# A change to a kernel

A Trainium2 kernel in raw Bass for eight cores. Each change is traced through the code before it is run; then its result is given, and at the end why.

## The inputs

From the reference program:

~~~python
D_MODEL = 1024
BATCH = 16
SEQ = 4096
DEPTH = 2
MOBA_HEADS = 8
MOBA_HEAD_DIM = D_MODEL // 16
MOBA_WIDTH = MOBA_HEADS * MOBA_HEAD_DIM
MOBA_BLOCK = 256
MOBA_TOP_BLOCKS = 3
MOBA_QUERY_BLOCK = 128
ROPE_THETA = 500000.0
ROPE_DIM = MOBA_HEAD_DIM // 4
GLA_HEADS = 4
GLA_KEY_DIM = D_MODEL // 8
GLA_VAL_DIM = D_MODEL // 8
GLA_K_WIDTH = GLA_HEADS * GLA_KEY_DIM
GLA_V_WIDTH = GLA_HEADS * GLA_VAL_DIM
GLA_GATE_RANK = 16
GLA_GATE_TAU = 16.0
GLA_CHUNK = 64
N_BRANCHES = 2
IN_SPLITS = (MOBA_WIDTH, MOBA_WIDTH, MOBA_WIDTH, GLA_K_WIDTH, GLA_K_WIDTH, GLA_V_WIDTH, GLA_V_WIDTH, GLA_GATE_RANK, D_MODEL, D_MODEL)
IN_COLS = 3 * MOBA_WIDTH + 2 * GLA_K_WIDTH + 2 * GLA_V_WIDTH + GLA_GATE_RANK + N_BRANCHES * D_MODEL
FFN_DIM = 7 * D_MODEL // 2
N_EXPERTS = 8
TOP_K = 2
EXPERT_DIM = 7 * D_MODEL // 2
MOE_TOKEN_BLOCK = 1024
N_DENSE_LAYERS = (DEPTH + 1) // 2
N_MOE_LAYERS = DEPTH // 2
DEEPNORM_ALPHA = (2 * DEPTH) ** 0.25
DEEPNORM_BETA = (8 * DEPTH) ** -0.25
def setup_inputs(seed: int = 0) -> dict:
    key = jax.random.key(seed)
    ks = jax.random.split(key, 20)
    def nrm(k, shape, scale):
        return jax.random.normal(k, shape, jnp.float32) * scale
    return {
        "x": nrm(ks[0], (BATCH, SEQ, D_MODEL), 1.0),
        "w_in": nrm(ks[1], (DEPTH, D_MODEL, IN_COLS), D_MODEL ** -0.5),
        "w_gla_gate_up": nrm(ks[2], (DEPTH, GLA_GATE_RANK, GLA_K_WIDTH), GLA_GATE_RANK ** -0.5),
        "b_gla_gate": nrm(ks[3], (DEPTH, GLA_K_WIDTH), 0.1),
        "gla_norm_g": 1.0 + nrm(ks[4], (DEPTH, GLA_V_WIDTH), 0.02),
        "w_branch_a": nrm(ks[5], (DEPTH, MOBA_WIDTH, D_MODEL), MOBA_WIDTH ** -0.5 * DEEPNORM_BETA),
        "w_branch_b": nrm(ks[6], (DEPTH, GLA_V_WIDTH, D_MODEL), GLA_V_WIDTH ** -0.5 * DEEPNORM_BETA),
        "w_out": nrm(ks[7], (DEPTH, D_MODEL, D_MODEL), D_MODEL ** -0.5 * DEEPNORM_BETA),
        "ln_mix_g": 1.0 + nrm(ks[8], (DEPTH, D_MODEL), 0.02),
        "ln_mix_b": nrm(ks[9], (DEPTH, D_MODEL), 0.02),
        "ffn_w_gate": nrm(ks[10], (N_DENSE_LAYERS, D_MODEL, FFN_DIM), D_MODEL ** -0.5),
        "ffn_w_up": nrm(ks[11], (N_DENSE_LAYERS, D_MODEL, FFN_DIM), D_MODEL ** -0.5),
        "ffn_w_down": nrm(ks[12], (N_DENSE_LAYERS, FFN_DIM, D_MODEL), FFN_DIM ** -0.5 * DEEPNORM_BETA),
        "moe_w_router": nrm(ks[13], (N_MOE_LAYERS, D_MODEL, N_EXPERTS), D_MODEL ** -0.5),
        "moe_w_gate": nrm(ks[14], (N_MOE_LAYERS, N_EXPERTS, D_MODEL, EXPERT_DIM), D_MODEL ** -0.5),
        "moe_w_up": nrm(ks[15], (N_MOE_LAYERS, N_EXPERTS, D_MODEL, EXPERT_DIM), D_MODEL ** -0.5),
        "moe_w_down": nrm(ks[16], (N_MOE_LAYERS, N_EXPERTS, EXPERT_DIM, D_MODEL), EXPERT_DIM ** -0.5 * DEEPNORM_BETA),
        "ln_ffn_g": 1.0 + nrm(ks[17], (DEPTH, D_MODEL), 0.02),
        "ln_ffn_b": nrm(ks[18], (DEPTH, D_MODEL), 0.02),
    }
~~~

## The kernel

This version passes the check below. Parts that the changes do not touch are left out, as marked.

~~~python
import math
from contextlib import ExitStack
import numpy as np
import concourse.bass as bass
import concourse.mybir as mybir
from concourse.bass_utils import run_bass_kernel_spmd
F32 = mybir.dt.float32
BF16 = mybir.dt.bfloat16
I32 = mybir.dt.int32
AF = mybir.ActivationFunctionType
ALU = mybir.AluOpType
AX = mybir.AxisListType
D = 1024
DEPTH = 2
MH, MD = 8, 64
MBLK = 256
GH, GK = 4, 128
FF = 3584
NE = 8
# ... lines 20 to 22 left out
G = 512
NEG = -240000.0
# ... lines 25 to 55 left out
class Sched:
# ... lines 57 to 59 left out
        self.ops = {e: [] for e in ENGS}
        self.nsem = 0
        self.all_res = []
        self.live_streams = []
        self.free_streams = {"pool": [], "sp": []}
    def res(self, name):
        r = Res(name)
        self.all_res.append(r)
        return r
    def _newsem(self, name):
        self.nsem += 1
        return self.stack.enter_context(self.nc.semaphore(f"{name[:40]}_{self.nsem}"))
# ... lines 72 to 99 left out
    def op(self, eng, fn, reads=(), writes=()):
# ... lines 101 to 105 left out
        st = Stream(name)
        st.sem = self._newsem(name[:48])
        return st
    def dma(self, q, out, in_, reads=(), writes=(), sres=None, load=True, stream=None, fn=None):
        o = Op(q, fn if fn is not None else (lambda e: e.dma_start(out=out, in_=in_)))
        o.is_dma = True
        st = stream if stream is not None else (sres.stream_w if load else sres.stream_r)
        if stream is None and (st is None or st.count >= DMA_EPOCH or st.q != q):
            fl = self.free_streams[q]
            while fl and fl[-1].count >= DMA_EPOCH - 64:
                fl.pop()
            if fl:
                st = fl.pop()
            else:
                st = Stream(sres.name + ("_w" if load else "_r"))
                st.sem = self._newsem(st.name[:48])
                st.q = q
            self.live_streams.append(st)
            if load:
                sres.stream_w = st
            else:
                sres.stream_r = st
        st.count += 1
        o.stream = st
        o.dval = st.count * 16
        self._collect(o, reads, writes)
# ... lines 132 to 138 stand in the diff
            self.op(e, lambda e_: e_.drain(), reads=(), writes=allr)
        for r in allr:
            r.stream_w = None
            r.stream_r = None
        for st in self.live_streams:
            self.free_streams[st.q].append(st)
        self.live_streams = []
    def emit(self, final_tokens=()):
        nc = self.nc
        esems = {}
        for e in ENGS:
            cnt = 0
            ep = 0
            for o in self.ops[e]:
# ... lines 153 to 160 left out
                if (e, ep) not in esems:
                    esems[(e, ep)] = self._newsem(f"s_{e}_{ep}")
# ... lines 163 to 202 left out
def block_table():
    tab = {}
    n = 0
    def add(key):
        nonlocal n
        tab[key] = n
        n += 1
    for l in range(DEPTH):
        for name, _ in INP:
# ... lines 212 to 232 left out
    def __init__(self, S=4096, NSEQ=2, layers=(0, 1), do_mix=True, do_ffn=True, dbg=False, parts="AB", skip=()):
        self.S = S
        self.NSEQ = NSEQ
        self.T = S * NSEQ
        self.layers = layers
        self.do_mix = do_mix
        self.do_ffn = do_ffn
        self.dbg = dbg
        self.parts = parts
        self.sparse = True
        self.skip = set(skip)
def build_program(cfg):
    S_, NSEQ, T = cfg.S, cfg.NSEQ, cfg.T
    NG = S_ // G
    NTS = S_ // 128
    NBK = S_ // MBLK
    nc = bass.Bass("TRN2", target_bir_lowering=False)
    def din(name, shape, dt=F32):
        return nc.dram_tensor(name, list(shape), dt, kind="ExternalInput").ap()
# ... lines 252 to 294 left out
    wsc_d = nc.dram_tensor("wsc", [BASE_M, 128, 4096], BF16, kind="Internal").ap()
# ... lines 296 to 299 left out
    wsc = _W()
    x1s = nc.dram_tensor("x1s", [T, D], F32, kind="Internal").ap()
    xs1 = nc.dram_tensor("xs1", [T, D], F32, kind="Internal").ap()
    yas = nc.dram_tensor("yas", [T // G, 128, 4, G], BF16, kind="Internal").ap()
    xts = nc.dram_tensor("xts", [T // G, 128, 8, G], BF16, kind="Internal").ap()
# ... lines 305 to 307 left out
    if cfg.dbg:
        NGT = T // G
        for nm, shp in (("ya", [NGT, 128, 4, 512]), ("ybT", [NGT, 128, 4, G]), ("yaT", [NGT, 128, 4, G]), ("QT", [NGT, 128, MH, G]),
                        ("mT", [NGT, 128, 8, G]), ("BT", [NGT, 16, MH, G])):
            dbg_t[nm] = nc.dram_tensor("dbg_" + nm, shp, BF16, kind="ExternalOutput").ap()
    with ExitStack() as top:
        S = Sched(nc, top)
        r_wsc = [S.res(f"wsc{i}") for i in range(NBLKS)]
        r_x1s = [S.res(f"x1s{i}") for i in range(T // G)]
        r_xs1 = [S.res(f"xs1{i}") for i in range(T // G)]
        r_yas = [S.res(f"yas{i}") for i in range(T // G)]
# ... lines 319 to 329 stand in the diff
            b = tab[key]
            if view == "c8":
                dst = wsc[b].rearrange("p (c n) -> p c n", c=8)
                s = src.rearrange("(c p) n -> p c n", p=128)
            elif view == "c4":
                dst = wsc[b].rearrange("p (c n) -> p c n", c=4)
                s = src.rearrange("(c p) n -> p c n", p=128)
            elif view == "d":
                for half in range(2):
                    dst = wsc[b][:, half * 2048:(half + 1) * 2048].rearrange("p (c n) -> p c n", c=4)
                    s = src[:, half * 512:(half + 1) * 512].rearrange("(c p) n -> p c n", p=128)
                    pre["ops"].append(S.dma("pool", dst, s, writes=[r_wsc[b]] if half else [], sres=r_wsc[b], load=True, stream=pre["st"]))
                return
            elif view == "lg":
                dst = wsc[b][:, 0:128].rearrange("p (c n) -> p c n", c=8)
                s = src.rearrange("(c p) n -> p c n", p=128)
            pre["ops"].append(S.dma("pool", dst, s, writes=[r_wsc[b]], sres=r_wsc[b], load=True, stream=pre["st"]))
        def prepass_layer(l):
# ... lines 348 to 374 stand in the diff
            return st.enter_context(nc.sbuf_tensor(f"{name}_{sbn['n']}", list(shape), dt))
        psb = [top.enter_context(nc.psum_tensor(f"ps{i}", [128, 512], F32)) for i in range(8)]
        r_ps = [S.res(f"ps{i}") for i in range(8)]
        identb = sb(top, "identb", [128, 128], BF16)
        r_ident = S.res("ident")
        S.dma("pool", identb[:], c_ident, writes=[r_ident], sres=r_ident)
        lgR = sb(top, "lgR", [128, T // 128, NE], F32)
# ... lines 382 to 408 left out
        def MM(out, lhsT, rhs, start, stop, R, W, **kw):
            S.op("pe", lambda e: e.matmul(out, lhsT=lhsT, rhs=rhs, start=start, stop=stop, **kw), reads=R, writes=W)
        def TR(out, in_, ident, R, W):
            S.op("pe", lambda e: e.transpose(out=out, in_=in_, identity=ident), reads=R, writes=W)
        def ACT(out, in_, func, R, W, **kw):
            S.op("act", lambda e: e.activation(out=out, in_=in_, func=func, **kw), reads=R, writes=W)
        def V(eng, meth, R, W, **kw):
            S.op(eng, lambda e: getattr(e, meth)(**kw), reads=R, writes=W)
# ... lines 417 to 434 left out
            ACT(stt[:, ks, 14], stt[:, ks, 14], AF.Sqrt, [r_st], [r_st])
        def ln_coef(stt, r_st, ks):
            V("dve", "reciprocal", [r_st], [r_st], out=stt[:, ks, 14], in_=stt[:, ks, 14])
            V("dve", "scalar_tensor_tensor", [r_st], [r_st], out=stt[:, ks, 15], in0=stt[:, ks, 12], scalar=-1.0, in1=stt[:, ks, 14],
              op0=ALU.mult, op1=ALU.mult)
        def ln_apply(x, r_x, stt, r_st, k, gb, bb, r_gb, out, r_out):
# ... lines 441 to 448 stand in the diff
            def cload(st, name, shape, dt, src, q="pool"):
                t = sb(st, name, shape, dt)
                r = S.res(name)
                S.dma(q, t[:], src, reads=[r_ident], writes=[r], sres=r)
                return t, r
            with ExitStack() as st:
              if "A" in cfg.parts:
                  wqkv = []
                  for name in ("qm", "km", "vm"):
                      off = dict(INP)[name]
                      wqkv.append(cload(st, "w_" + name, [128, 8, 512], BF16, w_in[l][:, off:off + 512].rearrange("(c p) n -> p c n", p=128)))
                  cc, r_cc = cload(st, "cc", [128, NTS, 16], F32, c_cc.rearrange("(t p) k -> p t k", p=128), q="sp")
                  ss, r_ss = cload(st, "ss", [128, NTS, 16], F32, c_ss.rearrange("(t p) k -> p t k", p=128), q="sp")
                  cmb, r_cmb = cload(st, "cmb", [128, 128], BF16, c_cmb[0][:, 0:128])
                  onesb = sb(st, "onesb", [128, 1], BF16)
                  r_ones = S.res("onesb")
                  V("pool", "memset", [], [r_ones], ap=onesb[:], constant=1.0)
                  KT = sb(st, "KT", [80, MH, S_], BF16)
                  r_KT = [S.res(f"KT{g}") for g in range(NG)]
# ... lines 468 to 470 left out
                  for h in range(1, MH):
                      rr = S.res(f"oh{h}")
                      S.dma("sp", KT[64:80, h, :], KT[64:80, 0, :], reads=[r_oh], writes=[rr], sres=rr)
                      r_ohc.append(rr)
                  VA = sb(st, "VA", [128, NTS, 4, 192], BF16)
                  r_VA = [S.res(f"VA{g}") for g in range(NG)]
                  for g in range(NG):
                      V("pool", "memset", [], [r_VA[g]], ap=VA[:, g * 4:(g + 1) * 4, :, 64:128], constant=1.0)
                  kmT = sb(st, "kmT", [80, MH, 16], BF16)
                  r_kmT = S.res("kmT")
                  xf = [sb(st, f"xf{i}", [128, D], F32) for i in range(2)]
                  r_xf = [S.res(f"xf{i}") for i in range(2)]
                  xb = [sb(st, f"xb{i}", [128, D], BF16) for i in range(2)]
# ... lines 484 to 493 stand in the diff
                  for i in range(2):
                      V("dve", "memset", [], r_QTs[i] + r_BTs[i], ap=QTs[i][64:80, :, :], constant=0.0)
                  gsb = sb(st, "gsb", [128, 3, 128], F32)
# ... lines 497 to 504 stand in the diff
                  r_rp = S.res("rp")
# ... lines 506 to 593 stand in the diff
                          for h in range(MH):
                              MM(pg[:, h * 16:(h + 1) * 16], QTb[:, h, t * 128:(t + 1) * 128], kmT[:, h, :], True, True,
                                 [r_QTb[t], r_BTb[t], r_kmT], [r_ps[pgi]])
                          g0 = gsb[:, 0, :]
                          g1 = gsb[:, 1, :]
                          e1 = gsb[:, 2, :]
                          V("dve", "tensor_tensor", [r_ps[pgi], r_pmt], [r_gsb], out=g0, in0=pg, in1=pmt[:, bb_, 0, :], op=ALU.mult)
                          V("dve", "tensor_tensor", [r_gsb, r_pmt], [r_gsb], out=g0, in0=g0, in1=pmt[:, bb_, 1, :], op=ALU.add)
                          g03 = g0.rearrange("p (h j) -> p h j", h=MH)
                          g13 = g1.rearrange("p (h j) -> p h j", h=MH)
                          e13 = e1.rearrange("p (h j) -> p h j", h=MH)
                          src3 = g03
                          for k in range(3):
                              V("dve", "tensor_reduce", [r_gsb], [r_gm], out=gm[:, k, :], in_=src3, axis=AX.X, op=ALU.max)
                              if k == 2:
                                  break
                              mb = gm[:, k, :].unsqueeze(2).broadcast_to([128, MH, 16])
                              V("dve", "tensor_tensor", [r_gsb, r_gm], [r_gsb], out=e13, in0=src3, in1=mb, op=ALU.is_ge)
                              V("dve", "scalar_tensor_tensor", [r_gsb], [r_gsb], out=g13, in0=e13, scalar=-BIG, in1=src3,
                                op0=ALU.mult, op1=ALU.add)
                              src3 = g13
                          mb = gm[:, 2, :].unsqueeze(2).broadcast_to([128, MH, 16])
# ... lines 616 to 636 stand in the diff
                          n = G - q0
                          si = PST[ring["st"] % len(PST)]
                          ring["st"] += 1
                          MM(psb[si][:, 0:n], KT[:, h, c * 128:(c + 1) * 128], QTb[:, h, q0:G], True, gk != g,
                             [r_KT[gk], r_oh] + r_ohc + r_QB, [r_ps[si]])
                          if gk == g:
                              MM(psb[si][:, 0:128], identb[:], cmb[:], False, True, [r_ident, r_cmb], [r_ps[si]])
                          pi = ring["pt"] % NPT
                          ring["pt"] += 1
                          ACT(PT[pi][:, 0:n], psb[si][:, 0:n], AF.Exp, [r_ps[si]], [r_PT[pi]], scale=1.0 / 8.0)
                          slots[(h, c)] = (pi, q0, n)
                      def emit_pv(h, c):
                          gk = c // 4
                          hh, pr = h % 2, h // 2
                          PACC = PACCS[hh]
                          acc = psb[PACC]
                          pi, q0, n = slots.pop((h, c))
                          MM(acc[:, q0:G], VA[:, c, pr, hh * 64:hh * 64 + 128], PT[pi][:, 0:n], c == 0, c == nch - 1,
# ... lines 655 to 663 stand in the diff
                          if pre is not None:
# ... lines 665 to 690 stand in the diff
                  set_ring(st, 6)
                  uu, r_uu = cload(st, "uu_B", [128, 128], F32, c_u)
                  tri, r_tri = cload(st, "tri_B", [128, 128], F32, c_tri)
                  lnm_g, r_lng = cload(st, "lnm_g_B", [128, D], F32, ln_mg[l].partition_broadcast(128))
                  lnm_b, r_lnb = cload(st, "lnm_b_B", [128, D], F32, ln_mb[l].partition_broadcast(128))
                  gnt, r_gnt = cload(st, "gnt_B", [128, 512], F32, gn_g[l].partition_broadcast(128))
                  wupa = sb(st, "wupa_B", [32, 512], BF16)
                  r_wupa = S.res("wupa")
                  V("pool", "memset", [], [r_wupa], ap=wupa[:], constant=0.0)
# ... lines 700 to 708 left out
                  xT = sb(st, "xT_B", [128, 8, G], BF16)
                  r_xT = S.res("xT")
                  yaT = sb(st, "yaTb_B", [128, 4, G], BF16)
                  r_yaT = S.res("yaTb")
# ... lines 713 to 755 left out
                  ring = {"big": 0, "x": 0, "ln": 0}
                  pbigB = [0, 1, 2, 4, 5]
                  def nbig():
                      i = pbigB[ring["big"] % len(pbigB)]
                      ring["big"] += 1
                      return i
                  for s in range(NSEQ):
                      V("pool", "memset", [], [r_stf[0]], ap=stf[:], constant=0.0)
                      V("pool", "memset", [], [r_stb[0]], ap=stb[:], constant=0.0)
                      for g in range(NG):
                          tok0 = s * S_ + g * G
# ... lines 767 to 770 left out
                          def proj_tm(key, consume):
                              wv, rw = wload((l, key), "c8")
# ... lines 773 to 778 left out
                          wv, rw = wload((l, "lg"), "lg")
# ... lines 780 to 870 left out
                          for half in range(2):
                              ga_v, rga = wload((l, f"ga{half}"), "c8")
                              gb_v, rgb = wload((l, f"gb{half}"), "c8")
                              for mm_ in range(4):
# ... lines 875 to 884 left out
                                  V("dve", "tensor_tensor", [r_ps[pi], r_sg[0]], [r_sg[0]], out=sg[:, 0, :], in0=psb[pi][:], in1=sg[:, 0, :], op=ALU.mult)
                                  pi = nbig()
                                  for c in range(8):
                                      MM(psb[pi][:], gb_v[:, c, cs], xT[:, c, :], c == 0, c == 7, [r_xT, rgb], [r_ps[pi]])
                                  ACT(sg[:, 1, :], psb[pi][:], AF.Sigmoid, [r_ps[pi]], [r_sg[1]])
                                  pi = nbig()
                                  for c in range(4):
                                      MM(psb[pi][:], wb_v[:, c, ms], ybT[:, c, :], c == 0, c == 3, [r_ybT, rwb], [r_ps[pi]])
                                  V("dve", "tensor_tensor", [r_ps[pi], r_sg[1]], [r_sg[1]], out=sg[:, 1, :], in0=psb[pi][:], in1=sg[:, 1, :], op=ALU.mult)
                                  V("dve", "tensor_tensor", [r_sg[0], r_sg[1]], [r_mT], out=mT[:, m, :], in0=sg[:, 0, :], in1=sg[:, 1, :], op=ALU.add)
# ... lines 895 to 900 stand in the diff
                              i = ring["ln"] % 2
                              ring["ln"] += 1
                              r0 = tok0 + t * 128
                              S.dma("pool", tin[i][:], x_src[r0:r0 + 128, :], reads=[r_xsrc[gi]], writes=[r_tin[i]], sres=r_tin[i])
                              for half, (wv_, rw_) in enumerate(((wo_v0, rwo0), (wo_v1, rwo1))):
                                  pi = nbig()
                                  for c in range(8):
                                      MM(psb[pi][:], mT[:, c, t * 128:(t + 1) * 128], wv_[:, c, :], c == 0, c == 7, [r_mT, rw_], [r_ps[pi]])
# ... lines 909 to 918 left out
        def phase_ffn(l, dst, r_dst, is_final):
            NGRPS = T // G
            with ExitStack() as st:
# ... lines 922 to 927 left out
                xf = [[sb(st, f"fxf{i}_{t}", [128, D], F32) for t in range(4)] for i in range(2)]
                r_xf = [[S.res(f"fxf{i}_{t}") for t in range(4)] for i in range(2)]
                xb = [sb(st, f"fxb{i}", [128, D], BF16) for i in range(2)]
                r_xb = [S.res(f"fxb{i}") for i in range(2)]
                xT = [sb(st, f"fxT{i}", [128, 8, G], BF16) for i in range(2)]
# ... lines 933 to 941 left out
                ring = {"big": 0, "sg": 0, "yo": 0}
                PTR = 7
                def nbig():
                    i = ring["big"] % 7
                    ring["big"] += 1
                    return i
                def load_x(gi):
                    for t in range(4):
                        r0 = gi * G + t * 128
                        S.dma("sp", xf[gi % 2][t][:], x1s[r0:r0 + 128, :], reads=[r_x1s[gi]], writes=[r_xf[gi % 2][t]], sres=r_xf[gi % 2][t])
                def cast_x(gi, t):
                    V("pool", "tensor_copy", [r_xf[gi % 2][t]], [r_xb[t % 2]], out=xb[t % 2][:], in_=xf[gi % 2][t][:])
                def trans_x(gi, t):
                    ptr = psb[PTR][:].bitcast(BF16).rearrange("p (c n) -> p c n", c=8)
                    for c in range(8):
                        TR(ptr[:, c, :], xb[t % 2][:, c * 128:(c + 1) * 128], identb[:], [r_xb[t % 2], r_ident], [r_ps[PTR]])
                    V("dve", "tensor_copy", [r_ps[PTR]], [r_xT[gi % 2][t]], out=xT[gi % 2][:, :, t * 128:(t + 1) * 128], in_=ptr)
# ... lines 959 to 964 left out
                def norm(gi):
# ... lines 966 to 968 left out
                    for t in range(4):
                        i = ring["yo"] % 2
                        ring["yo"] += 1
                        r0 = gi * G + t * 128
# ... lines 973 to 1028 left out
        def phase_moe(l, dst, r_dst, is_final):
# ... lines 1030 to 1036 left out
            with ExitStack() as so:
# ... lines 1038 to 1045 left out
                with ExitStack() as st:
                    R = S.res("route")
# ... lines 1048 to 1080 left out
                    L = lgR[:]
# ... lines 1082 to 1202 left out
                with ExitStack() as st:
# ... lines 1204 to 1216 left out
                    def nbig():
                        i = ring["big"] % 7
                        ring["big"] += 1
                        return i
# ... lines 1221 to 1241 left out
                    def trans_x(n, q):
                        ptr = psb[PTR][:].bitcast(BF16).rearrange("p (c n) -> p c n", c=8)
                        for c in range(8):
                            TR(ptr[:, c, :], xg[n % 2][q][:, c * 128:(c + 1) * 128], identb[:], [r_xg[n % 2][q], r_ident], [r_ps[PTR]])
                        V("dve", "tensor_copy", [r_ps[PTR]], [r_xT[n % 2][q]], out=xT[n % 2][:, :, q * 128:(q + 1) * 128], in_=ptr)
# ... lines 1247 to 1292 left out
                with ExitStack() as st:
# ... lines 1294 to 1298 left out
                    NBUF = 6
                    y0, y1, tin, yo = ([sb(st, f"{nm}{i}", [128, D], F32) for i in range(NBUF)] for nm in ("oy0_", "oy1_", "otin", "oyo"))
# ... lines 1301 to 1313 left out
                    for i in range(NT + 1):
# ... lines 1315 to 1321 left out
                        if i > 0:
# ... lines 1323 to 1325 left out
                            r0 = (i - 1) * 128
                            o = S.dma("sp", dst[r0:r0 + 128, :], yo[b][:], reads=[r_yo[b]], writes=[r_dst[r0 // G]], sres=r_yo[b], load=False)
                            if is_final:
                                final_tokens.append(o)
                        if i + PRE < NT:
                            fetch(i + PRE)
# ... lines 1332 to 1355 stand in the diff
                          sres=r_x1s[gi])
            if not cfg.do_ffn:
                for gi in range(T // G):
                    o = S.dma("pool", y_out[gi * G:(gi + 1) * G, :], x1s[gi * G:(gi + 1) * G, :], reads=[r_x1s[gi]], writes=[r_yout[gi]],
# ... lines 1360 to 1365 stand in the diff
                else:
                    ph(l, xs1, r_xs1, False)
        stats = S.emit(final_tokens)
        print("instr/wait per engine:", stats, "sems:", S.nsem, flush=True)
    return nc
def host_consts(S_):
# ... lines 1372 to 1384 left out
    blk = np.arange(16)[:, None]
# ... lines 1386 to 1403 left out
def kernel(**inputs):
    ncores = 8
    S_ = 4096
# ... lines 1407 to 1421 left out
    res = run_bass_kernel_spmd(nc, in_maps, core_ids=list(range(ncores)))
    out = np.concatenate([np.asarray(r["y"]).reshape(nseq, S_, D) for r in res.results], axis=0)
    return out.astype(np.float32)
~~~

## The check

Each version is built for the chip and then run in the instruction-level simulator with its race detector on. The run must end, and the outputs must be finite and agree with the reference within bounds. A version can fail by a data race, a semaphore race, a deadlock, NaN or inf, wrong values, a read of memory that it has not written, or a refusal by the build. The simulator fills memory that was never written with NaN and refuses most reads of bytes that still belong to an earlier tile. The race detector takes semaphore waits and drains, with what follows from them, as order. Queue order serves between TensorE's matmuls and transposes, except in the row-tile case below; on another engine it does not order a compute instruction's write after an earlier compute instruction's read, whatever the distance. It also counts as data races, when nothing orders them, two engines on one PSUM bank and 32-partition quadrant, reads included; two matmuls from different row tiles of one tiling mode into one bank and quadrant; and two Pool instructions in which different Q7 cores both read or both write the same 16 partitions, the cores being counted from each operand's start partition. A wait on an engine's compute instruction covers its earlier compute instructions. Most reads of SBUF or PSUM bytes last written under another tensor's name are refused, padding included.

## Change 1, to the kernel above

~~~diff
--- before.py
+++ after.py
@@ -132,7 +132,7 @@
         self.ops[q].append(o)
         return o
     def barrier(self):
-        allr = list(self.all_res)
+        allr = [r for r in self.all_res if not r.name.startswith("wsc")]
         for e in ENGS:
             if e == "sp":
                 continue
@@ -319,11 +319,13 @@
         r_xts = [S.res(f"xts{i}") for i in range(T // G)]
         final_tokens = []
         r_dbg = S.res("dbg")
-        pre = {"st": None, "ops": []}
+        pre = {"st": None, "ops": [], "name": None, "done": set()}
         def pre_begin(name):
             pre["st"] = S.new_stream(name)
             pre["ops"] = []
+            pre["name"] = name
         def pre_end():
+            pre["done"].add(pre["name"])
             for o in pre["ops"]:
                 o.dval = pre["st"].count * 16
         def conv(key, src, view):
@@ -348,27 +350,40 @@
             pre_begin(f"pre_l{l}")
             for name, off in INP[3:]:
                 conv((l, name), w_in[l][:, off:off + 512], "c8")
+                yield
             conv((l, "lg"), w_in[l][:, LG_OFF:LG_OFF + 16], "lg")
             conv((l, "wa"), w_ba[l], "c4")
+            yield
             conv((l, "wb"), w_bb[l], "c4")
+            yield
             conv((l, "wo0"), w_o[l][:, 0:512], "c8")
+            yield
             conv((l, "wo1"), w_o[l][:, 512:1024], "c8")
             pre_end()
+            yield
         def prepass_ffn():
             pre_begin("pre_ffn")
             for i in range(7):
                 conv(("f", "g", i), f_g[0][:, i * 512:(i + 1) * 512], "c8")
+                yield
                 conv(("f", "u", i), f_u[0][:, i * 512:(i + 1) * 512], "c8")
+                yield
                 conv(("f", "d", i), f_d[0][i * 512:(i + 1) * 512, :], "d")
-            pre_end()
+                if i == 6:
+                    pre_end()
+                yield
         def prepass_moe(experts=range(NE)):
             for e in experts:
                 pre_begin(f"pre_moe{e}")
                 for i in range(7):
                     conv(("m", e, "g", i), m_g[0][e][:, i * 512:(i + 1) * 512], "c8")
+                    yield
                     conv(("m", e, "u", i), m_u[0][e][:, i * 512:(i + 1) * 512], "c8")
+                    yield
                     conv(("m", e, "d", i), m_d[0][e][i * 512:(i + 1) * 512, :], "d")
-                pre_end()
+                    if i == 6:
+                        pre_end()
+                    yield
         sbn = {"n": 0}
         def sb(st, name, shape, dt):
             sbn["n"] += 1
@@ -441,8 +456,7 @@
             ACT(x[:], x[:], AF.Identity, [r_x, r_st], [r_x], scale=stt[:, k, 14:15], bias=stt[:, k, 15:16])
             V("pool", "tensor_tensor", [r_x] + r_gb, [r_x], out=x[:], in0=x[:], in1=gb[:], op=ALU.mult)
             V("pool", "tensor_tensor", [r_x] + r_gb, [r_out], out=out, in0=x[:], in1=bb[:], op=ALU.add)
-        def phase_mixer(l, x_src, r_xsrc, hooks=(), router=False):
-            hooks = list(hooks)
+        def phase_mixer(l, x_src, r_xsrc, router=False):
             pbig = [0, 1]
             pst = [3, 4]
             PACCS, PTR, PMISC = (2, 5), 6, 7
@@ -484,10 +498,12 @@
                   r_xb = [S.res(f"xb{i}") for i in range(2)]
                   xT = sb(st, "xT", [128, 8, G], BF16)
                   r_xTt = [S.res(f"xT{t}") for t in range(4)]
-                  QA = sb(st, "QA", [128, 4, 512], BF16)
-                  r_QA = [S.res(f"QA{t}") for t in range(4)]
+                  QA = sb(st, "QA", [128, 2, 512], BF16)
+                  r_QA = [[S.res(f"QA{t}{k}") for k in "rc"] for t in range(2)]
                   KA = sb(st, "KA", [128, 4, 512], BF16)
-                  r_KA = [S.res(f"KA{t}") for t in range(4)]
+                  r_KA = [[S.res(f"KA{t}{k}") for k in "rc"] for t in range(4)]
+                  VS = sb(st, "VS", [128, 4, 512], BF16)
+                  r_VS = [S.res(f"VS{t}") for t in range(4)]
                   QTs = [sb(st, f"QT{i}", [80, MH, G], BF16) for i in range(2)]
                   r_QTs = [[S.res(f"QT{i}_{t}") for t in range(4)] for i in range(2)]
                   r_BTs = [[S.res(f"BT{i}_{t}") for t in range(4)] for i in range(2)]
@@ -497,8 +513,8 @@
                   r_gsb = S.res("gsb")
                   gm = sb(st, "gm", [128, 3, 8], F32)
                   r_gm = S.res("gm")
-                  bias_tm = sb(st, "bias_tm", [128, 128], BF16)
-                  r_btm = S.res("bias_tm")
+                  bias_tm = sb(st, "bias_tm", [128, 2, 128], BF16)
+                  r_btm = [S.res("bias_tm0"), S.res("bias_tm1")]
                   pmt = sb(st, "pmt", [128, 2, 3, 128], F32)
                   r_pmt = S.res("pmt")
                   rp = sb(st, "rp", [128, 2, 8, 16], F32)
@@ -506,88 +522,89 @@
                   NPT = 4
                   PT = [sb(st, f"PT{i}", [128, G], BF16) for i in range(NPT)]
                   r_PT = [S.res(f"PT{i}") for i in range(NPT)]
-                  rcp = sb(st, "rcp", [128, G], F32)
-                  r_rcp = [S.res("rcp0"), S.res("rcp1")]
-                  yaT = [sb(st, f"yaT{i}", [128, 4, G], BF16) for i in range(2)]
-                  r_yaT = [[S.res(f"yaT{i}_{h}") for h in range(MH)] for i in range(2)]
-                  ring = {"big": 0, "st": 0, "pt": 0, "x": 0}
-                  PST, PACCS, PBIG, PTR = (0, 1, 2), (3, 4), (5, 6), 7
+                  den = sb(st, "den", [128, G], F32)
+                  yraw = sb(st, "yraw", [128, G], F32)
+                  r_den = [S.res("den0"), S.res("den1")]
+                  r_yraw = [S.res("yraw0"), S.res("yraw1")]
+                  yaT = sb(st, "yaT", [128, 4, G], BF16)
+                  r_yaT = S.res("yaT")
+                  ring = {"big": 0, "st": 0, "pt": 0}
+                  PST, PACCS, PBIG = (0, 1, 2), (3, 4), (5, 6, 7)
+                  NTL = T // 128
                   def nbig():
                       i = PBIG[ring["big"] % len(PBIG)]
                       ring["big"] += 1
                       return i
-                  NSTEP = 28
-                  def prelude(s, g):
+                  NSTEP = 50
+                  def load_x(n):
+                      if n < NTL:
+                          S.dma("sp", xf[n % 2][:], x_src[n * 128:(n + 1) * 128, :], reads=[r_xsrc[n // 4]], writes=[r_xf[n % 2]], sres=r_xf[n % 2])
+                  def cast_x(n):
+                      if n < NTL:
+                          i = n % 2
+                          V("pool", "tensor_copy", [r_xf[i]], [r_xb[i]], out=xb[i][:], in_=xf[i][:])
+                          load_x(n + 2)
+                  def trans_x(n):
+                      i, t = n % 2, n % 4
+                      pi = nbig()
+                      pv = psb[pi][:].bitcast(BF16).rearrange("p (c n) -> p c n", c=8)
+                      for c in range(8):
+                          TR(pv[:, c, :], xb[i][:, c * 128:(c + 1) * 128], identb[:], [r_xb[i], r_ident], [r_ps[pi]])
+                      V("dve", "tensor_copy", [r_ps[pi]], [r_xTt[t]], out=xT[:, :, t * 128:(t + 1) * 128], in_=pv)
+                      cast_x(n + 1)
+                  def proj(wi, t, consume):
+                      wv, rw = wqkv[wi]
+                      pi = nbig()
+                      for c in range(8):
+                          MM(psb[pi][:], xT[:, c, t * 128:(t + 1) * 128], wv[:, c, :], c == 0, c == 7, [r_xTt[t], rw], [r_ps[pi]])
+                          if c == 3:
+                              yield
+                      consume(psb[pi], r_ps[pi])
+                      yield
+                  def rope(ps, rps, tt, dst, r_dst):
+                      p3 = ps[:].rearrange("p (h d) -> p h d", h=MH)
+                      d3 = dst.rearrange("p (h d) -> p h d", h=MH)
+                      ccb = cc[:, tt, :].unsqueeze(1).broadcast_to([128, MH, 16])
+                      ssb = ss[:, tt, :].unsqueeze(1).broadcast_to([128, MH, 16])
+                      ACT(d3[:, :, 16:64], p3[:, :, 16:64], AF.Copy, [rps], [r_dst[1]])
+                      V("dve", "tensor_tensor", [rps, r_cc], [r_rp], out=rp[:, 0, :, :], in0=p3[:, :, 0:16], in1=ccb, op=ALU.mult)
+                      V("dve", "tensor_tensor", [rps, r_ss], [r_rp], out=rp[:, 1, :, 0:8], in0=p3[:, :, 8:16], in1=ssb[:, :, 0:8], op=ALU.mult)
+                      V("dve", "tensor_tensor", [rps, r_ss], [r_rp], out=rp[:, 1, :, 8:16], in0=p3[:, :, 0:8], in1=ssb[:, :, 8:16], op=ALU.mult)
+                      V("dve", "tensor_tensor", [r_rp], [r_dst[0]], out=d3[:, :, 0:16], in0=rp[:, 0, :, :], in1=rp[:, 1, :, :], op=ALU.add)
+                  def split_heads(src, r_src, dst, wres):
+                      pi = nbig()
+                      pv = psb[pi][:].bitcast(BF16).rearrange("p (c n) -> p c n", c=8)
+                      for pr in range(4):
+                          TR(pv[:, pr, :], src[:, pr * 128:(pr + 1) * 128], identb[:], r_src + [r_ident], [r_ps[pi]])
+                      for hh in range(2):
+                          V("dve", "tensor_copy", [r_ps[pi]], [wres], out=dst[:, hh::2, :], in_=pv[hh * 64:(hh + 1) * 64, 0:4, :])
+                  def split_K(g, t):
+                      tt = g * 4 + t
+                      split_heads(KA[:, t, :], r_KA[t], KT[0:64, :, tt * 128:(tt + 1) * 128], r_KT[g])
+                  def v_view(g, t):
+                      return VA[:, g * 4 + t, :, :].rearrange("p a (k d) -> p a k d", k=3)[:, :, 0:3:2, :]
+                  def prelude(s, g, staged):
                       QTb, r_QTb, r_BTb = QTs[g % 2], r_QTs[g % 2], r_BTs[g % 2]
                       tok0 = s * S_ + g * G
                       gi = tok0 // G
-                      ptr8 = psb[PTR][:].bitcast(BF16).rearrange("p (c n) -> p c n", c=8)
+                      n0 = tok0 // 128
+                      if g == 0:
+                          V("dve", "memset", [], [r_kmT], ap=kmT[:], constant=0.0)
                       for bb_ in range(2):
                           blk = g * 2 + bb_
                           S.dma("sp", pmt[:, bb_, 0, :], c_pm[blk].partition_broadcast(128), reads=[r_ident], writes=[r_pmt], sres=r_pmt)
                           S.dma("sp", pmt[:, bb_, 1, :], c_pa[blk].partition_broadcast(128), reads=[r_ident], writes=[r_pmt], sres=r_pmt)
                           S.dma("sp", pmt[:, bb_, 2, :], c_own[blk].partition_broadcast(128), reads=[r_ident], writes=[r_pmt], sres=r_pmt)
-                      xi = []
-                      for t in range(4):
-                          i = ring["x"] % 2
-                          ring["x"] += 1
-                          xi.append(i)
-                          r0 = tok0 + t * 128
-                          S.dma("sp", xf[i][:], x_src[r0:r0 + 128, :], reads=[r_xsrc[gi]], writes=[r_xf[i]], sres=r_xf[i])
-                          V("pool", "tensor_copy", [r_xf[i]], [r_xb[i]], out=xb[i][:], in_=xf[i][:])
-                          for c in range(8):
-                              TR(ptr8[:, c, :], xb[i][:, c * 128:(c + 1) * 128], identb[:], [r_xb[i], r_ident], [r_ps[PTR]])
-                          V("dve", "tensor_copy", [r_ps[PTR]], [r_xTt[t]], out=xT[:, :, t * 128:(t + 1) * 128], in_=ptr8)
-                          yield
-                      S.dma("sp", xts[gi], xT[:], reads=r_xTt, writes=[r_xts[gi]], sres=r_xTt[0], load=False)
-                      def rope_to(dst, r_dst):
-                          def consume(t, ps, rps):
-                              tt = g * 4 + t
-                              p3 = ps[:].rearrange("p (h d) -> p h d", h=MH)
-                              d3 = dst[:, t, :].rearrange("p (h d) -> p h d", h=MH)
-                              ccb = cc[:, tt, :].unsqueeze(1).broadcast_to([128, MH, 16])
-                              ssb = ss[:, tt, :].unsqueeze(1).broadcast_to([128, MH, 16])
-                              V("dve", "tensor_tensor", [rps, r_cc], [r_rp], out=rp[:, 0, :, :], in0=p3[:, :, 0:16], in1=ccb, op=ALU.mult)
-                              V("dve", "tensor_tensor", [rps, r_ss], [r_rp], out=rp[:, 1, :, 0:8], in0=p3[:, :, 8:16], in1=ssb[:, :, 0:8], op=ALU.mult)
-                              V("dve", "tensor_tensor", [rps, r_ss], [r_rp], out=rp[:, 1, :, 8:16], in0=p3[:, :, 0:8], in1=ssb[:, :, 8:16], op=ALU.mult)
-                              V("dve", "tensor_tensor", [r_rp], [r_dst[t]], out=d3[:, :, 0:16], in0=rp[:, 0, :, :], in1=rp[:, 1, :, :], op=ALU.add)
-                              ACT(d3[:, :, 16:64], p3[:, :, 16:64], AF.Copy, [rps], [r_dst[t]])
-                          return consume
-                      def cons_v(t, ps, rps):
-                          tt = g * 4 + t
-                          ov = VA[:, tt, :, :].rearrange("p a (k d) -> p a k d", k=3)[:, :, 0:3:2, :]
-                          ACT(ov, ps[:].rearrange("p (a k d) -> p a k d", a=4, k=2), AF.Copy, [rps], [r_VA[g]])
-                      for (wv, rw), consume in zip(wqkv, (rope_to(QA, r_QA), rope_to(KA, r_KA), cons_v)):
-                          for t in range(4):
-                              pi = nbig()
-                              for c in range(8):
-                                  MM(psb[pi][:], xT[:, c, t * 128:(t + 1) * 128], wv[:, c, :], c == 0, c == 7,
-                                     [r_xTt[t], rw], [r_ps[pi]])
-                              consume(t, psb[pi], r_ps[pi])
-                              yield
-                      def split_heads(src, r_src, t, dst, wres):
+                      def kmean(b):
+                          pk = nbig()
                           for pr in range(4):
-                              TR(ptr8[:, pr, :], src[:, t, pr * 128:(pr + 1) * 128], identb[:], [r_src, r_ident], [r_ps[PTR]])
+                              for k2 in range(2):
+                                  MM(psb[pk][:, pr:pr + 1], KA[:, 2 * b + k2, pr * 128:(pr + 1) * 128], onesb[:, 0:1], k2 == 0, k2 == 1,
+                                     r_KA[2 * b + k2] + [r_ones], [r_ps[pk]])
                           for hh in range(2):
-                              V("dve", "tensor_copy", [r_ps[PTR]], [wres], out=dst[:, hh::2, :], in_=ptr8[hh * 64:(hh + 1) * 64, 0:4, :])
-                      for t in range(4):
-                          tt = g * 4 + t
-                          split_heads(KA, r_KA[t], t, KT[0:64, :, tt * 128:(tt + 1) * 128], r_KT[g])
-                          if t % 2 == 1:
-                              pk = nbig()
-                              for pr in range(4):
-                                  for k2 in range(2):
-                                      MM(psb[pk][:, pr:pr + 1], KA[:, t - 1 + k2, pr * 128:(pr + 1) * 128], onesb[:, 0:1], k2 == 0, k2 == 1,
-                                         [r_KA[t - 1 + k2], r_ones], [r_ps[pk]])
-                              blk = g * 2 + t // 2
-                              for hh in range(2):
-                                  V("dve", "tensor_scalar_mul", [r_ps[pk]], [r_kmT], out=kmT[0:64, hh::2, blk],
-                                    in0=psb[pk][hh * 64:(hh + 1) * 64, 0:4], scalar1=1.0 / MBLK)
-                          yield
-                      for t in range(4):
-                          split_heads(QA, r_QA[t], t, QTb[0:64, :, t * 128:(t + 1) * 128], r_QTb[t])
-                          yield
-                      for t in range(4):
+                              V("dve", "tensor_scalar_mul", [r_ps[pk]], [r_kmT], out=kmT[0:64, hh::2, g * 2 + b],
+                                in0=psb[pk][hh * 64:(hh + 1) * 64, 0:4], scalar1=1.0 / MBLK)
+                      def gate(t):
                           bb_ = t // 2
                           pgi = nbig()
                           pg = psb[pgi][:, 0:128]
@@ -616,21 +633,65 @@
                           V("dve", "tensor_tensor", [r_gsb, r_gm], [r_gsb], out=e13, in0=g03, in1=mb, op=ALU.is_ge)
                           V("dve", "tensor_tensor", [r_gsb, r_pmt], [r_gsb], out=e1, in0=e1, in1=pmt[:, bb_, 0, :], op=ALU.mult)
                           V("dve", "tensor_tensor", [r_gsb, r_pmt], [r_gsb], out=e1, in0=e1, in1=pmt[:, bb_, 2, :], op=ALU.add)
-                          V("dve", "tensor_scalar", [r_gsb], [r_btm], out=bias_tm[:], in0=e1, scalar1=-1.0, scalar2=-NEG,
+                          V("dve", "tensor_scalar", [r_gsb], [r_btm[t % 2]], out=bias_tm[:, t % 2, :], in0=e1, scalar1=-1.0, scalar2=-NEG,
                             op0=ALU.add, op1=ALU.mult)
-                          pb = psb[PTR][:].bitcast(BF16)[0:16, :].rearrange("p (h n) -> p h n", h=MH)
+                      def bias_T(t):
+                          pi = nbig()
+                          pb = psb[pi][:].bitcast(BF16)[0:16, :].rearrange("p (h n) -> p h n", h=MH)
                           for h in range(MH):
-                              TR(pb[:, h, :], bias_tm[:, h * 16:(h + 1) * 16], identb[:], [r_btm, r_ident], [r_ps[PTR]])
-                          V("dve", "tensor_copy", [r_ps[PTR]], [r_BTb[t]], out=QTb[64:80, :, t * 128:(t + 1) * 128], in_=pb)
-                          yield
+                              TR(pb[:, h, :], bias_tm[:, t % 2, h * 16:(h + 1) * 16], identb[:], [r_btm[t % 2], r_ident], [r_ps[pi]])
+                          V("dve", "tensor_copy", [r_ps[pi]], [r_BTb[t]], out=QTb[64:80, :, t * 128:(t + 1) * 128], in_=pb)
+                      trans_x(n0)
+                      yield
+                      for t in range(4 + 2):
+                          if t < 3:
+                              trans_x(n0 + t + 1)
+                              if t == 2:
+                                  S.dma("sp", xts[gi], xT[:], reads=r_xTt, writes=[r_xts[gi]], sres=r_xTt[0], load=False)
+                              yield
+                          if t < 4:
+                              tt = g * 4 + t
+                              yield from proj(0, t, lambda ps, rps: rope(ps, rps, tt, QA[:, t % 2, :], r_QA[t % 2]))
+                              if t > 0:
+                                  split_heads(QA[:, (t - 1) % 2, :], r_QA[(t - 1) % 2], QTb[0:64, :, (t - 1) * 128:t * 128], r_QTb[t - 1])
+                                  yield
+                              yield from proj(1, t, lambda ps, rps: rope(ps, rps, tt, KA[:, t, :], r_KA[t]))
+                              if t > 0 and not staged:
+                                  split_K(g, t - 1)
+                                  yield
+                              if staged:
+                                  yield from proj(2, t, lambda ps, rps: ACT(VS[:, t, :], ps[:], AF.Copy, [rps], [r_VS[t]]))
+                              else:
+                                  yield from proj(2, t, lambda ps, rps: ACT(v_view(g, t), ps[:].rearrange("p (a k d) -> p a k d", a=4, k=2),
+                                                                            AF.Copy, [rps], [r_VA[g]]))
+                          elif t == 4:
+                              split_heads(QA[:, 1, :], r_QA[1], QTb[0:64, :, 384:512], r_QTb[3])
+                              yield
+                              if not staged:
+                                  split_K(g, 3)
+                                  yield
+                          if t in (2, 4):
+                              kmean(t // 2 - 1)
+                              yield
+                          if 1 <= t <= 4:
+                              gate(t - 1)
+                              yield
+                          if t >= 2:
+                              bias_T(t - 2)
+                              yield
+                  def finish_staged(g):
+                      for t in range(4):
+                          split_K(g, t)
+                          V("pool", "tensor_copy", [r_VS[t]], [r_VA[g]], out=v_view(g, t),
+                            in_=VS[:, t, :].rearrange("p (a k d) -> p a k d", a=4, k=2))
                   def attend(s, g, pre):
                       QTb, r_QB = QTs[g % 2], r_QTs[g % 2] + r_BTs[g % 2]
                       gi = (s * S_ + g * G) // G
-                      yi = gi % 2
                       nch = 4 * (g + 1)
                       items = [(h, c) for h in range(MH) for c in range(nch)]
                       PIPE = 2
                       slots = {}
+                      post = []
                       def emit_st(h, c):
                           gk = c // 4
                           q0 = (c % 4) * 128 if gk == g else 0
@@ -655,9 +716,14 @@
                              [r_PT[pi], r_VA[gk]], [r_ps[PACC]], skip_group_check=True)
                           if c == nch - 1:
                               y0, d0 = hh * 64, 64 - hh * 64
-                              V("dve", "reciprocal", [r_ps[PACC]], [r_rcp[hh]], out=rcp[y0:y0 + 64, :], in_=acc[d0:d0 + 64, :])
-                              V("dve", "tensor_tensor", [r_ps[PACC], r_rcp[hh]], [r_yaT[yi][h]], out=yaT[yi][y0:y0 + 64, pr, :],
-                                in0=acc[y0:y0 + 64, :], in1=rcp[y0:y0 + 64, :], op=ALU.mult)
+                              V("dve", "tensor_copy", [r_ps[PACC]], [r_den[hh]], out=den[y0:y0 + 64, :], in_=acc[d0:d0 + 64, :])
+                              V("dve", "tensor_copy", [r_ps[PACC]], [r_yraw[hh]], out=yraw[y0:y0 + 64, :], in_=acc[y0:y0 + 64, :])
+                              if hh == 1:
+                                  for q in range(2):
+                                      post.append(lambda q=q: V("dve", "reciprocal", r_den, r_den, out=den[:, q * 256:(q + 1) * 256],
+                                                                in_=den[:, q * 256:(q + 1) * 256]))
+                                  post.append(lambda pr=pr: V("pool", "tensor_tensor", r_den + r_yraw, [r_yaT], out=yaT[:, pr, :],
+                                                              in0=yraw[:], in1=den[:], op=ALU.mult))
                       total = len(items) + PIPE
                       done = 0
                       for idx in range(total):
@@ -665,26 +731,38 @@
                               while done * total < NSTEP * idx:
                                   next(pre, None)
                                   done += 1
+                          if idx % 20 == 19:
+                              next(convs, None)
                           if idx < len(items):
                               emit_st(*items[idx])
+                          if post:
+                              post.pop(0)()
                           if idx >= PIPE:
                               emit_pv(*items[idx - PIPE])
-                      S.dma("sp", yas[gi], yaT[yi][:], reads=r_yaT[yi], writes=[r_yas[gi]], sres=r_yaT[yi][0], load=False)
-                      if hooks:
-                          hooks.pop(0)()
+                      while post:
+                          post.pop(0)()
+                      S.dma("sp", yas[gi], yaT[:], reads=[r_yaT], writes=[r_yas[gi]], sres=r_yaT, load=False)
                       if pre is not None:
                           for _ in pre:
                               pass
+                  load_x(0)
+                  load_x(1)
+                  cast_x(0)
+                  for _ in prelude(0, 0, False):
+                      pass
                   for s in range(NSEQ):
-                      V("dve", "memset", [], [r_kmT], ap=kmT[:], constant=0.0)
-                      for _ in prelude(s, 0):
-                          pass
-                      if s == 0 and l == cfg.layers[0]:
-                          prepass_layer(l)
                       for g in range(NG):
-                          attend(s, g, prelude(s, g + 1) if g + 1 < NG else None)
-            while hooks:
-                hooks.pop(0)()
+                          if g + 1 < NG:
+                              attend(s, g, prelude(s, g + 1, False))
+                          elif s + 1 < NSEQ:
+                              attend(s, g, prelude(s + 1, 0, True))
+                              finish_staged(0)
+                          else:
+                              attend(s, g, None)
+            convs_until(f"pre_l{l}")
+            if l == cfg.layers[-1]:
+                for _ in convs:
+                    pass
             S.barrier()
             with ExitStack() as st:
               if "B" in cfg.parts:
@@ -895,6 +973,9 @@
                           if cfg.dbg:
                               final_tokens.append(S.dma("pool", dbg_t["ybT"][gi], ybT[:], reads=[r_ybT], writes=[r_dbg], sres=r_dbg))
                               final_tokens.append(S.dma("pool", dbg_t["mT"][gi], mT[:], reads=[r_mT], writes=[r_dbg], sres=r_dbg))
+                          if l != cfg.layers[-1]:
+                              for _ in range(3):
+                                  next(convs, None)
                           wo_v0, rwo0 = wload((l, "wo0"), "c8")
                           wo_v1, rwo1 = wload((l, "wo1"), "c8")
                           for t in range(4):
@@ -1332,24 +1413,27 @@
             S.barrier()
         r_xin = [S.res(f"xin{i}") for i in range(T // G)]
         r_yout = [S.res(f"yout{i}") for i in range(T // G)]
-        pend = []
-        for n_, l in enumerate(cfg.layers):
-            if not (n_ == 0 and cfg.do_mix):
-                pend.append(lambda l=l: prepass_layer(l))
-            if l % 2 == 0:
-                pend.append(prepass_ffn)
-            else:
-                for e in range(NE):
-                    pend.append(lambda e=e: prepass_moe([e]))
+        def all_convs():
+            for l in cfg.layers:
+                if cfg.do_mix and "B" in cfg.parts:
+                    yield from prepass_layer(l)
+                if l % 2 == 0:
+                    yield from prepass_ffn()
+            for l in cfg.layers:
+                if l % 2 == 1:
+                    yield from prepass_moe()
+        convs = all_convs()
+        def convs_until(name):
+            while name not in pre["done"] and next(convs, 0) != 0:
+                pass
         if not cfg.do_mix:
-            while pend:
-                pend.pop(0)()
+            for _ in convs:
+                pass
         last = cfg.layers[-1]
         for l in cfg.layers:
             src, rsrc = (x_in, r_xin) if l == cfg.layers[0] else (xs1, r_xs1)
             if cfg.do_mix:
-                hk, pend = pend, []
-                phase_mixer(l, src, rsrc, hooks=hk, router=(l % 2 == 1 and cfg.do_ffn and cfg.sparse))
+                phase_mixer(l, src, rsrc, router=(l % 2 == 1 and cfg.do_ffn and cfg.sparse))
             if (not cfg.do_mix) or ("B" not in cfg.parts):
                 for gi in range(T // G):
                     S.dma("pool", x1s[gi * G:(gi + 1) * G, :], src[gi * G:(gi + 1) * G, :], reads=[rsrc[gi]], writes=[r_x1s[gi]],
@@ -1360,6 +1444,8 @@
                               sres=r_yout[gi])
                     final_tokens.append(o)
             if cfg.do_ffn:
+                if l % 2 == 0:
+                    convs_until("pre_ffn")
                 ph = phase_moe if (l % 2 == 1 and cfg.sparse) else phase_ffn
                 if l == last:
                     ph(l, y_out, r_yout, True)
~~~

### Trace

1. The diff, hunk by hunk.
 - `barrier`: `allr` no longer holds the `wsc` resources.
 - `pre`: gains `name` and `done`; `pre_end` records the name.
 - The `prepass_*` functions become generators that yield between conversions.
 - `phase_mixer`: loses `hooks`.
 - Buffers: `QA` has 2 tiles; `r_QA` and `r_KA` become pairs of resources "r" and "c"; `VS` is new; `bias_tm` has 2 slots; `den` and `yraw` replace `rcp`; `yaT` is single.
 - Banks: `PBIG` becomes (5, 6, 7), and `PTR` is dropped.
 - `prelude`: pipelined by tile, with `load_x`, `cast_x`, `trans_x`, `proj`, `rope`, `split_heads`, `kmean`, `gate`, `bias_T` and a staged form.
 - `attend`: the normalisation is postponed, and `convs` is advanced inside the loop.
 - Phase B and the driver: `convs` pulled 3 per group; `all_convs` and `convs_until` replace `pend`.

2. Barrier. Does dropping `wsc` leave a conversion unordered with a later access? Conversions go DRAM to DRAM, so reused SBUF is not involved. Their streams come from `new_stream` and never enter `live_streams`, so a barrier does not recycle their semaphores. The DMA in `wload` lists `r_wsc[b]` as read and depends on the writing op, whose `dval` becomes `pre["st"].count * 16`, the full total. The Trainium skill warns that a partial count says nothing about which bytes landed; the full total is what is awaited, provided that the conversion was traced before the reader and `pre_end` ran before `emit`.

3. Did it run? `convs_until(f"pre_l{l}")` stands before phase B, and `next(convs, 0) != 0` stays true while the generator yields `None`. `prepass_layer` calls `pre_end()` before its last `yield`, and `prepass_ffn` does so at `i == 6` before its yield. `convs_until("pre_ffn")` precedes `phase_ffn`. The last layer drains `convs` before its barrier, so the MoE blocks are finished. Order of creation is l0, ffn, l1, moe, one stream open at a time. Nothing is open here.

4. Input pipeline. Start: loads 0 and 1, then `cast_x(0)`, which reads `xf[0]` and reloads it with tile 2. `trans_x(0)` reads `xb[0]` and casts tile 1 into `xb[1]`. At n = 3, tile 4 is cast into `xb[0]`, whose reader `trans_x(2)` is recorded in `r_xb[0]`. At the end `n < NTL` with NTL = 64 stops loads and casts. All four `xT` tiles are written before the `xts` DMA at `t == 2`. Sound.

5. Tile loop, t = 0..5. `gate(0)` runs at t = 1 after tile 0 of Q is split, and `bias_T(0)` at t = 2. `gate(2)` rewrites `bias_tm` slot 0 at t = 3, after `bias_T(0)`. Does a gate need a block mean not yet formed? `gate(2)` needs block 2g; `kmean(0)` ran at t = 2. `gate(0)` sees its own block column as zero; the later product with `pmt[:, bb_, 0, :]` and sum with `pmt[:, bb_, 2, :]` treat the own block separately. `kmean(1)` runs at t = 4 after KA tiles 2 and 3. At t = 4, `QA[:, 1, :]` is tile 3. The lambdas naming `t` and `tt` run inside the same iteration, before either changes.

6. Staged form. During `attend(s, 7)` the queries use `QTs[1]`, while `prelude(s + 1, 0, True)` writes `QTs[0]`; K stays in `KA` and V in `VS`. `finish_staged` writes `KT` and `VA` afterwards, with the readers in `r_KT[0]` and `r_VA[0]`. `VS` is written by ACT before the Pool copy, `r_VS[t]` joining them. Resetting `kmT` at that time touches no gate of sequence s.

7. Accumulation. `proj` yields after c = 3, so score and PV matmuls come between halves of a group. Those use banks 0 to 4; the open group is in 5, 6 or 7, and the generator starts no other group meanwhile. A `first_mm` clears bits only in its own bank. Closed.

8. Normalisation. `den` and `yraw` are filled from `acc`, both copies on DVE. The three postponed ops are popped on the next three indices, and the next head writes `den` at the earliest four indices later (nch = 4), so the emission order is right. Pool's product reads only SBUF. SBUF growth nets to about a quarter KiB: VS +4, den and yraw +2 over rcp, QA −2, yaT −4, bias +0.25.

9. `rope`. The new order is `ACT(d3[:, :, 16:64], p3[:, :, 16:64], AF.Copy, [rps], [r_dst[1]])`, then DVE `tensor_tensor` with `[rps, r_cc]`, `[rps, r_ss]`, `[rps, r_ss]`, writing `r_rp`, and the final add writing `r_dst[0]`. Both `p3` views lie in the one bank `psb[pi]`, on all 128 partitions. Does anything order the ACT read against the three DVE reads? ACT lists `rps` as read and `r_dst[1]` as written. DVE lists `rps`, `r_cc` or `r_ss` as read and `r_rp` and `r_dst[0]` as written. They share only `rps`, which both merely read.

10. The removed version is informative. There the DVE add wrote `r_dst[t]` and the ACT copy afterwards wrote the same `r_dst[t]`, so ACT waited for the add and with it for DVE's earlier PSUM reads. The split into `for k in "rc"` takes that write-after-write wait away. The destination columns are disjoint, so the bytes in `QA` and `KA` are safe, but the bank is not.

11. First trip by hand: t = 0, Q projection. `trans_x(n0)` takes bank 5, `trans_x(n0 + 1)` bank 6, and `proj(0, 0)` bank 7. After the c = 7 matmul, ACT and DVE each wait for that matmul alone. ACT then streams 384 elements per partition while DVE makes its first 128-element read. The Trainium skill states that a ScalarE read with a VectorE read in one bank and quadrant raises `PSUM_COLLISION`, disjoint columns included. The check counts the pair as a data race.

12. Could `_collect` order readers of a PSUM resource between engines? Its lines are left out. `r_ps` are made by the ordinary `S.res`, and no printed line gives them special treatment. If it did serialise them, the DVE add would already follow ACT, and splitting the resource would gain nothing.

13. Weighing. Conversions, staging, gate order and accumulation all close. The ACT and DVE reads of one bank in `rope` remain unordered, on every Q and K tile from the first. The forecast is a data race as a PSUM bank conflict, with the unseen `_collect` as the main doubt.

Verdict before the run: it fails with a data race (chance of passing: 20 in 100).

### Result

The version failed with a data race.

~~~text
PsumBankConflict: PSUM bank conflict (core 0): DVE READ(ps7) and the earlier Activation READ(ps7) both use PSUM bank 7, partitions 0-31, and nothing orders them: the earlier instruction is Activation instruction #1 and engine DVE is only synchronized with Activation instructions through #0.
Prior Instruction I-88089 : ACT Activation out=[dt.bfloat16@QA_19_set+16:[[1024, 128], [64, 8], [1, 48]]] in=[dt.float32@ps7_set+16:[[512, 128], [64, 8], [1, 48]], 0, 1, 0] func=ActivationFunctionType.Copy  update:S[s_act_0_52]++1
Current Instruction I-113533 : DVE TensorTensor out=[dt.float32@rp_28_set:[[256, 128], [1, 128]]] in=[dt.float32@ps7_set:[[512, 128], [64, 8], [1, 16]], dt.float32@cc_7_set:[[512, 128], [0, 8], [1, 16]]] op=AluOpType.mult  update:S[s_dve_0_53]++1
~~~

## Trying a fix

Steps 9 to 11 found it: on `ps7`, the ACT copy into `QA_19` is Activation #1, while the DVE multiply into `rp_28` waits only through #0. The repair must order that first DVE read after ACT; naming `r_rp` as an ACT write does so.

~~~diff
--- before.py
+++ after.py
@@ -567,5 +567,5 @@
                       ccb = cc[:, tt, :].unsqueeze(1).broadcast_to([128, MH, 16])
                       ssb = ss[:, tt, :].unsqueeze(1).broadcast_to([128, MH, 16])
-                      ACT(d3[:, :, 16:64], p3[:, :, 16:64], AF.Copy, [rps], [r_dst[1]])
+                      ACT(d3[:, :, 16:64], p3[:, :, 16:64], AF.Copy, [rps], [r_dst[1], r_rp])
                       V("dve", "tensor_tensor", [rps, r_cc], [r_rp], out=rp[:, 0, :, :], in0=p3[:, :, 0:16], in1=ccb, op=ALU.mult)
                       V("dve", "tensor_tensor", [rps, r_ss], [r_rp], out=rp[:, 1, :, 0:8], in0=p3[:, :, 8:16], in1=ssb[:, :, 0:8], op=ALU.mult)
~~~

The first multiply writes `r_rp`, so it now waits for the copy, and later DVE reads follow it. The copy also waits for the previous rope's add, which cannot form a cycle in program order. No semaphore stream or SBUF byte is added. `_collect` is unseen, but the old `r_dst[t]` ordering likely relied on the same write-after-write wait. The staged prelude and long-lived conversions could still hide a second fault. Chance of passing: 84 in 100.

The patched version passed the check.

The run confirms that the one-line patch orders the two engines' reads and that no second fault shows under the check; the patched version was not run on a chip. It cures the fault with a real wait and adds more order than needed. Through `r_rp`, which ACT never touches, each copy after the first also waits for the previous rope's add, giving up that overlap. The ACT copy still comes first. That direction was a choice, although the try says "must": a copy that waits for the last of the three DVE reads, as before the change, would also keep the two engines apart.

## Why change 1 failed

The rule is that two engines on one bank and quadrant conflict when nothing orders them, reads included. It comes from the check's text and the Trainium skill's PSUM page. Before the change the shared `r_dst[t]` protected these lines, because the copy came after the add. Putting ACT first would alone have lost the order of the three DVE reads.

A chip would be harmed where the reads overlap: that page measured ScalarE and VectorE reads raising `PSUM_COLLISION`, mostly with wrong data. This kernel on a chip is not run.

The trace in hindsight. The forecast was right. Step 9 decided it, by setting the ACT and DVE resource lists side by side; step 10 found the lost wait and step 11 the bank. One false word stands in step 11: "ACT and DVE each wait for that matmul alone". The first DVE multiply lists `[rps, r_cc]`, and `cc` is loaded by `cload`, so it depends on that DMA as well; the conflict is unaffected. The SBUF sum in step 8 recounts to a quarter KiB. Step 12 rested on the left-out `_collect`; the result settles that it did not order these two readers. Step 2 rested on the left-out `wload`; the patched version, which keeps those lines, supports it under the check.

To carry over. When a change splits a dependency resource or reorders the instructions that share it, check whether the old shared write was also the only thing ordering two engines' accesses, reads included, to one PSUM bank and quadrant. Disjoint columns do not make that order unnecessary.
